# A change to a kernel

A Trainium2 kernel in raw Bass. Each change is traced through the code before it is run; then its result is given, and at the end why.

## The inputs

From the reference program:

~~~python
D_MODEL = 1024
BATCH = 1
SEQ = 512
DEPTH = 1
CHUNK = 64
QBLK = 128
N_MIXERS = 4
N_MEM = 256
ATT_HEADS = 16
ATT_HD = D_MODEL // ATT_HEADS
ML_HEADS = 4
ML_DK = D_MODEL // 2 // ML_HEADS
ML_DV = D_MODEL // ML_HEADS
GLA_HEADS = 4
GLA_DK = D_MODEL // 2 // GLA_HEADS
GLA_DV = D_MODEL // GLA_HEADS
GLA_RANK = 16
GLA_TAU = 16.0
XA_HEADS = 4
XA_HD = D_MODEL // XA_HEADS
D_FF = 2816
CONV_W = 3
DN_ALPHA = (2.0 * DEPTH) ** 0.25
DN_BETA = (8.0 * DEPTH) ** -0.25
LN_EPS = 1e-5
RMS_EPS = 1e-6
FOX_F_BIAS = 2.0
ML_F_BIAS = 3.0
SB_IN = 3 * D_MODEL
FOX_IN = 3 * D_MODEL + ATT_HEADS
ML_WIDTHS = [ML_HEADS * ML_DK, ML_HEADS * ML_DK, ML_HEADS * ML_DV, ML_HEADS * ML_DV, ML_HEADS, ML_HEADS]
GLA_WIDTHS = [GLA_HEADS * GLA_DK, GLA_HEADS * GLA_DK, GLA_HEADS * GLA_DV, GLA_HEADS * GLA_DV, GLA_RANK]
F32 = jnp.float32
HEAD_A = 64
N_HEADS_A = 8
C_A = N_HEADS_A * HEAD_A
R_DECAY = 64
R_ICLR = 64
R_VRES = 32
GN_EPS = HEAD_A * 1e-5
C_B = 512
C_C = 512
N_POOL_GROUPS = 4
def setup_inputs(seed=0):
    out = dict(first_inputs(seed))
    for name, value in second_inputs(seed + 1).items():
        if name != "x":
            out[name + "_2"] = value
    return out
def setup_inputs(seed=0):
    import zlib
    import numpy as np
    out = dict(_drawn_inputs(seed))
    spreads = {}
    factors = {'ffn_conv_b': 4.148,
     'rwkv_w_up_2': 28.766,
     'rwkv_a0_2': 4.333,
     'rwkv_k_k_2': 13.595,
     'rwkv_gn_b_2': 7.606,
     'rwkv_k_a_2': 2.693}
    for name, (base, spread) in spreads.items():
        noise = np.random.default_rng([zlib.crc32(name.encode()), seed]).standard_normal(out[name].shape)
        drawn = base * np.exp(spread * noise) if base else spread * noise
        out[name] = __import__('jax').numpy.asarray(drawn.astype(out[name].dtype))
    for name, factor in factors.items():
        out[name] = (out[name] * factor).astype(out[name].dtype)
    return out
~~~

## The kernel

This version passes the check below. Parts that the changes do not touch are left out, as marked.

~~~python
import numpy as np
from contextlib import ExitStack
import concourse.bass as bass
from concourse import mybir
F32 = mybir.dt.float32
F32R = mybir.dt.float32r
ALU = mybir.AluOpType
ACT = mybir.ActivationFunctionType
P = 128
SEQ = 512
MEM = 256
D = 1024
# ... lines 13 to 15 left out
XA_HEADS = 4
D_FF = 2816
FFB = D_FF // P
NS = SEQ // P
CA = 4
# ... lines 21 to 38 left out
DOWN_UNITS = 3
# ... lines 40 to 49 left out
V_UNITS = [4, 6, 10, 12, 15, 17, 20, 22]
K_UNITS = [7, 25, 27, 30, 32, 35, U0["mem"], U0["mem"] + 1]
V_PAIRS = 4
X_PIECES = [(0, 2), (2, 4), (4, 6), (6, 8)]
VEC_WIDTHS = [("ln_g", 24), ("ln_b", 24), ("ffn_conv", 3 * 2 * FFB), ("ffn_conv_b", 2 * FFB), ("pre", 8), ("post", 8),
              ("mu", 17), ("w0", 4), ("a0", 4), ("k_k", 4), ("k_a", 4), ("r_k", 4), ("gn_w", 4), ("gn_b", 4),
# ... lines 56 to 63 left out
HB = 64
CONST_WIDTHS = [("ident", P), ("mean", P), ("heads", P), ("suffix", P), ("all", P), ("never", P), ("strict", P),
# ... lines 66 to 80 left out
def build_block(nc, w, xT, memT, vec, const, small, pool_count, outT):
    ctx = ExitStack()
    with ctx:
# ... lines 84 to 161 left out
        extra_lo = [at(f"extra_lo{j}", [P, UNIT], kb, F32R) for j, kb in enumerate(EXTRA_AT)]
        extra_stage = [at(f"extra_stage{j}", [P, UNIT], kb) for j, kb in enumerate(EXTRA_AT)]
        extra_hi = [at(f"extra_hi{j}", [P, UNIT], kb + 4, F32R) for j, kb in enumerate(EXTRA_AT)]
        levels = at("levels", [P, len(LEVELS) + 1, HB], 26)
        scan_keep = at("scan_keep", [P, SEQ], 29.5)
        rw_a = at("rw_a", [P, CA, SEQ], A0)
# ... lines 168 to 173 left out
        w_small = at("w_small", [P, 2, SEQ], A0 + 56)
        rw_e = at("rw_e", [P, CA, SEQ], A0 + 60)
        rw_t = at("rw_t", [P, CA, SEQ], A0 + 68)
        lora = at("lora", [P, SEQ], A0 + 84)
        rw_ld = at("rw_ld", [P, CA, SEQ], 80)
        rw_n = at("rw_n", [P, CA, SEQ], 88)
        omm = at("omm", [P, 17], A0 + 88.5)
        rw_b = at("rw_b", [P, CA, SEQ], A0 + 90)
        cen = at("cen", [P, CA, NS], A0 + 88.75)
        oka = at("oka", [P, CA], A0 + 89.5)
        tiny = at("tiny", [P, 1], A0 + 89.75)
        rw_f = at("rw_f", [P, CA, SEQ], 101.5)
# ... lines 186 to 216 left out
        t_hi = [at(f"t_hi{n}", [P, QB, HS], hi, F32R) for n, (hi, lo) in enumerate(T_AT)]
        t_lo = [at(f"t_lo{n}", [P, QB, HS], lo, F32R) for n, (hi, lo) in enumerate(T_AT)]
        t_val = [at(f"t_val{n}", [P, QB, HS], lo) for n, (hi, lo) in enumerate(T_AT)]
        S_AT = (A0 + 88, 24, 28, A0 + 92)
        s_hi = [at(f"s_hi{n}", [P, UNIT // 2], kb, F32R) for n, kb in enumerate(S_AT)]
        s_lo = [at(f"s_lo{n}", [P, UNIT // 2], kb + 2, F32R) for n, kb in enumerate(S_AT)]
        s_val = [at(f"s_val{n}", [P, UNIT // 2], kb + 2) for n, kb in enumerate(S_AT)]
        gates = at("gates", [P, 4, SEQ], A0 + 80)
        bt = at("bt", [P, 4, SEQ], 105.5)
        outs = at("outs", [P, 2, KB, SEQ // 2], 48)
        ps = ctx.enter_context(nc.psum_tensor("ps", [P, 8, 512], F32))
# ... lines 228 to 233 stand in the diff
            return ps[:, 2 + 3 * h:5 + 3 * h, :].rearrange("p b n -> p (b n)")
        def C(name, n=P):
            return con[:, C0[name]:C0[name] + n]
        def V(name, j=0):
            return vcol[:, bass.ds(V0[name] + j, 1)]
        ident = C("ident")
# ... lines 240 to 251 left out
        XO_MEAN, XO_VAR = [6, 4], [7, 5]
# ... lines 253 to 258 left out
        HALF = [slice(0, SEQ // 2), slice(SEQ // 2, SEQ)]
        def xo_cols(n):
            half = XO_PARTS[n][1]
            return slice(0, SEQ) if half is None else HALF[half]
# ... lines 263 to 300 left out
        BEFORE = {s: {n: sum(list(c.values())[:k]) for k, n in enumerate(c)} for s, c in EACH.items()}
        NORMS = {"wo": 0, "xo": 1, "down": 2}
# ... lines 303 to 347 left out
        rw_f_s = sem("rw_f")
        rw_kk_s = sem("rw_kk")
        rw_shifted_s = sem("rw_shifted")
        rw_tanh_s = sem("rw_tanh")
        rw_lora_mm_s = sem("rw_lora_mm")
        rw_sig_s = sem("rw_sig")
        rw_ss_mm_s = sem("rw_ss_mm")
        rw_sqrt_s = sem("rw_sqrt")
        rw_lc_s = sem("rw_lc")
        rw_e_s = sem("rw_e")
        rw_barg_s = sem("rw_barg")
        rw_bmm_s = sem("rw_bmm")
        rw_bonus_s = sem("rw_bonus")
        rw_bcopy_s = sem("rw_bcopy")
# ... lines 362 to 432 left out
        def _(sp):
            sp.dma_start(stage[:, 0, :], w[0]).then_inc(landed[0], 16)
            for a, (k0, k1) in enumerate(X_PIECES):
# ... lines 436 to 494 left out
        def _(pe):
            pe.sem_inc(unit_done, CREDIT)
            def product(out, u, slot, hi, lo, ready=None, blocks=8, k0=0, last_k=None, done=True, between=None):
                pe.wait_ge(wlo_made, 2 * u + 1)
                for k in range(blocks):
                    if k == 4:
                        pe.wait_ge(wlo_made, 2 * u + 2)
                    if between is not None and k in between:
                        between[k]()
                    if ready is not None:
                        pe.wait_ge(*ready(k))
                    if slot is None:
                        wh, wl = unit_hi(u)[:, k * P:(k + 1) * P], unit_lo(u)[:, k * P:(k + 1) * P]
                    else:
                        wh, wl = w_hi[:, slot, k * P:(k + 1) * P], w_lo[:, slot, k * P:(k + 1) * P]
                    first = k0 + k == 0
                    end = k0 + k == (blocks - 1 if last_k is None else last_k)
                    pe.matmul(out, wl, hi(k), start=first, stop=False)
                    pe.matmul(out, wh, lo(k), start=False, stop=False)
                    mm = pe.matmul(out, wh, hi(k), start=False, stop=end)
                if done:
                    mm.then_inc(unit_done, 1)
# ... lines 517 to 542 left out
            def x_rows(k):
                return x_hi[:, k, :]
            def x_rows_lo(k):
# ... lines 546 to 642 left out
            def pair(g):
# ... lines 644 to 648 left out
                product(ps[:, 1, :], u + 1, (u + 1) % RING, x_rows, x_rows_lo)
# ... lines 650 to 664 left out
                product(ps[:, 0, :], u + 3, (u + 3) % RING, x_rows, x_rows_lo,
                        between={5: lambda: later_sums(g, 1), 7: turns})
# ... lines 667 to 680 left out
            product(ps[:, 0, :], U0["wo"] - 1, (U0["wo"] - 1) % RING, x_rows, x_rows_lo)
            def wo_sums():
                for n, (made, key, src) in enumerate(((acc_made, "acc_made", "acc"), (acc2_made, "acc2_made", "acc2"))):
                    pe.wait_ge(made, KB + BEFORE[key]["wo"])
                    pe.matmul(ps[:, 2 + n, :], C("mean"), norm_tile("wo", src)[:], start=True, stop=True).then_inc(sums_done, 1)
# ... lines 686 to 695 left out
            def last_halves(hi, lo):
# ... lines 697 to 711 left out
                for half in range(2):
                    if half:
                        pe.wait_ge(evac, KB + 1 + (EV0["out"] + CREDIT))
                    for n, k in enumerate(PE_TILES):
                        pe.matmul(ps[:, ADD_BANK[half][n], HALF[0]], ident, H[:, k, HALF[half]], start=True, stop=False)
                    for n, k in enumerate(PE_TILES):
                        pe.wait_ge(fin0_s, KB // 2 * half + k // 2 + 1)
                        pe.matmul(ps[:, ADD_BANK[half][n], HALF[0]], ident, Y[:, k, HALF[half]], start=False, stop=True).then_inc(sums_done, 1)
            def half_sums(half):
                o = ps[:, SUM_BANK[half], HALF[0]]
                pe.wait_ge(acc2_made, KB + BEFORE["acc2_made"]["out"])
                pe.matmul(o, C("mean"), acc2[:, HALF[half]], start=True, stop=False)
                pe.wait_ge(sq_made, KB + half + BEFORE["sq_made"]["out"])
                pe.matmul(o, C("mean"), sqv[:, (KB - 1) % 2, HALF[half]], start=False, stop=True).then_inc(sums_done, 1)
            def tile(n, t, hi, lo, between=None):
# ... lines 727 to 731 left out
                product(ps[:, 6 if t == 2 and n != "out" else (u + (n == "wo")) % 2, :], u, u % RING, hi, lo, between=between)
# ... lines 733 to 741 left out
            mem_product(U0["mem"], 4, between={4: wo_sums})
            mem_product(U0["mem"] + 1, 5)
            def xa_scores(h):
# ... lines 745 to 748 left out
                for n, (q, k) in enumerate(((xq_hi, mk_hi), (xq_hi, mk_lo), (xq_lo, mk_hi))):
# ... lines 750 to 765 left out
            def xa_values(h):
# ... lines 767 to 770 left out
                for d in range(2):
                    cols = slice((2 * h + d) * P, (2 * h + d + 1) * P)
                    for n, (v, p) in enumerate(((mv_lo, pT_hi), (mv_hi, pT_hi), (mv_hi, pT_lo))):
# ... lines 774 to 780 left out
            for h in range(XA_HEADS):
                if h == 0:
                    two_products(U0["xq"], x_rows, x_rows_lo, lambda k: (xhi_made, k + 1 + BEFORE["xhi_made"]["wo"]),
                             lambda k: (x_ready, k + 1 + BEFORE["x_ready"]["wo"]))
                for d in range(2 if h else 0):
                    u = U0["xq"] + 2 * h + d
                    pe.wait_ge(evac, EV0["xq"] + 2 * h + d + CREDIT - 1)
                    product(ps[:, u % 2, :], u, u % RING, x_rows, x_rows_lo)
# ... lines 789 to 793 left out
            def xo_sums(half, parts=range(2)):
                for n in parts:
                    made, src, bank = ((acc_made, acc, XO_MEAN[half]), (acc2_made, acc2, XO_VAR[half]))[n]
                    pe.wait_ge(made, BEFORE["acc_made" if n == 0 else "acc2_made"]["xo"] + 8 + 2 * half)
                    pe.matmul(ps[:, bank, HALF[half]], C("mean"), src[:, HALF[half]], start=True, stop=True).then_inc(sums_done, 1)
            def xo_half(t, half, between):
                u, o = U0["xo"] + t, ps[:, XO_BANK[half][t], HALF[half]]
                for k in range(KB):
                    if not half and k % 4 == 0:
                        pe.wait_ge(wlo_made, 2 * u + 1 + k // 4)
                    if k in between:
                        between[k]()
# ... lines 806 to 821 left out
            def halves(u0, banks, key, half, order, ahead):
# ... lines 823 to 832 left out
                for at_n, (n, k) in enumerate(order):
# ... lines 834 to 859 left out
            for l in range(UP_HALVES, UP_BANKS):
                product(ps[:, l, :], U0["up"] + l, (U0["up"] + l) % RING, x_rows, x_rows_lo)
            def up_product(t, i=0):
                pe.wait_ge(ff_conv, UP_TURN * i + (t + 1))
                product(ps[:, t % UP_BANKS, :], UP_TURN * i + (U0["up"] + t), (U0["up"] + t) % RING, x_rows, x_rows_lo)
# ... lines 865 to 869 left out
            def down_tile(t, u, bank, first=False, between=None):
                for c in range(DOWN_UNITS):
                    product(ps[:, bank, :], u + c, (u + c) % RING,
# ... lines 873 to 875 left out
                            between=between if c == DOWN_UNITS - 1 else None)
# ... lines 877 to 884 left out
            def joint_sums():
                for n, (at_n, src) in enumerate(((MU, acc), (VAR, acc2), (GB, acc5), (GY, acc4), (ROOT2, acc3))):
                    pe.wait_ge(acc_made, acc_done(KB - 1, (0, 2, 1, 3, 4)[n]))
                    pe.matmul(joint_place(0, at_n), C("mean"), src[:, HALF[0]], start=True, stop=True).then_inc(sums_done, 1)
            def joint_early():
                for at_n, src in ((MU, acc), (VAR, acc2), (GB, acc5), (GY, acc4), (ROOT2, acc3)):
                    pe.matmul(joint_place(1, at_n), C("mean"), src[:, HALF[1]], start=at_n in (MU, GB, GY), stop=False,
                              skip_group_check=True)
            def joint_late(src, table):
                for at_n, m in table:
                    pe.matmul(joint_place(1, at_n), m, src, start=False, stop=True, skip_group_check=True).then_inc(sums_done, 1)
            def joint_y_sums():
                pe.wait_ge(y_made, BEFORE["y_made"]["down"] + CREDIT + KB + 1)
                joint_late(Y[:, KB - 1, HALF[1]], ((MU, C("mean")), (GB, mean_g[:, 2, :]), (GY, mean_g[:, 1, :])))
            def joint_square_sums():
                pe.wait_ge(sq_made, BEFORE["sq_made"]["down"] + KB + 1)
                joint_late(sqv[:, (KB - 1) % 2, HALF[1]], ((VAR, C("mean")), (ROOT2, mean_g[:, 0, :])))
# ... lines 902 to 915 left out
                    if half:
                        mm.then_inc(unit_done, 1)
                if not half:
                    mm.then_inc(half_tile_s, 1)
            pe.wait_ge(acc_made, BEFORE["acc_made"]["down"] + 1)
            pe.matmul(ps[:, 2, 0:3 * KB], C("mean"), gcol[:, 0:3, :].rearrange("p a n -> p (a n)"), start=True, stop=True).then_inc(sums_done, 1)
# ... lines 922 to 934 stand in the diff
            pe.wait_ge(y_made, BEFORE["y_made"]["down"] + CREDIT + KB)
            joint_early()
            halves(U0["rwkv"], SHIFT_BANK, "pre", 0, FIRST, {FIRST.index((0, 1)): joint_y_sums,
                                 FIRST.index((1, 0)): joint_square_sums,
                                 FIRST.index((2, 0)): lambda: pe.wait_ge(centred, BEFORE["centred"]["down"] + KB),
                                 FIRST.index((3, 0)): lambda: pe.wait_ge(normed, BEFORE["normed"]["down"] + KB),
                                 FIRST.index((4, 0)): lambda: pe.wait_ge(x_scaled, KB)})
# ... lines 942 to 964 stand in the diff
                return tile[rows, j, c * CH:(c + 1) * CH]
            def half(d):
                return slice(HB * d, HB * d + HB)
            def chunk_scores(c, q, bank, n):
                for h in heads_of(q):
                    rows = half(h % 2)
                    o = ps[:, bank + h % 4, :].rearrange("p (a n m) -> p a n m", a=2, n=2)[:, :, n, :]
                    mm = pe.matmul(o, chunk((rw_a, rw_k)[n], h // 2, c, rows),
                                   rw_rkk[rows, h // 2::2 * CA, c * CH:(c + 1) * CH],
# ... lines 974 to 996 left out
            def turn(c):
# ... lines 998 to 1000 left out
                for n, tile in enumerate((rw_a, rw_k, rw_v)):
# ... lines 1002 to 1118 left out
            def level(c, l):
# ... lines 1120 to 1135 left out
                for g in range(2):
# ... lines 1137 to 1143 left out
                    for h in range(4):
                        cols = slice((4 + h) * HB, (5 + h) * HB)
# ... lines 1146 to 1150 left out
            pe.wait_ge(rw_barg_s, CA + 1)
            pe.wait_ge(rw_bcopy_s, 1)
# ... lines 1153 to 1155 left out
            shifted(14, 1)
# ... lines 1157 to 1160 left out
            shifted(15, 1)
            for g in range(2):
                turned_x(0, g)
            shifted(16, 1)
# ... lines 1165 to 1198 left out
            def head_sums(hi, lo):
                for j in range(CA):
                    pe.matmul(ps[:, 4 + j, :], heads_r[:], lo[:, j, :], start=True, stop=False)
                    mm = pe.matmul(ps[:, 4 + j, :], heads_r[:], hi[:, j, :], start=False, stop=True)
                mm.then_inc(gn_mm_s, 1)
# ... lines 1204 to 1206 left out
            head_sums(y_hi, y_lo)
# ... lines 1208 to 1210 left out
            head_sums(sq_hi, sq_lo)
# ... lines 1212 to 1214 left out
            def mix(j):
# ... lines 1216 to 1218 left out
                pe.matmul(ps[:, 2 + j % 2, :], w_small[:, 1, j * P:(j + 1) * P], pld[:, j % 2, :],
                          start=True, stop=True).then_inc(pl_mm_s, 1)
            pe.wait_ge(gn_v_s, 1)
            for j in range(CA):
                for c in range(2):
                    b = U0["pool"] + 2 * j + c
                    pe.wait_ge(evac, EV0["pool"] + 2 * j + c + CREDIT - 1)
                    product(ps[:, b % 2, :], b, b % RING, x_rows, x_rows_lo)
                if j:
                    mix(j - 1)
            def seventh(out, wh, wl, hi, lo, start=False):
                for k in range(QB):
                    cols = slice(k * P, (k + 1) * P)
# ... lines 1232 to 1306 left out
        def _(act):
# ... lines 1308 to 1318 left out
            def take(dst, bank, n, width=SEQ, scale=1.0):
                act.wait_ge(unit_done, n)
                act.activation(dst, ps[:, bank, 0:width], ACT.Copy, scale=scale).then_inc(evac, 1)
# ... lines 1322 to 1328 left out
            act.activation(suffix[:], C("suffix"), ACT.Copy).then_inc(mask_made, 1)
            act.activation(every[:], C("all"), ACT.Copy).then_inc(mask_made, 1)
            act.activation(ident_r[:], ident, ACT.Copy).then_inc(mask_made, 1)
            act.activation(never[:, 0, :], C("never"), ACT.Copy).then_inc(mask_made, 1)
            act.activation(never[:, 1, :], C("never"), ACT.Copy).then_inc(mask_made, 1)
            split_hi(2)
            take(q_sb[:], 1, CREDIT + 1, scale=float(HD_A) ** -0.5)
# ... lines 1336 to 1338 left out
            def take_mem(u, bank, at=MEM):
                act.wait_ge(unit_done, u + CREDIT + 1)
                dst = mem_k[:, K_UNITS.index(u), :] if u in K_UNITS else mem_vT[:, V_UNITS.index(u) % 2, :]
                act.activation(dst, ps[:, bank, at:at + MEM], ACT.Copy).then_inc(evac, 1)
            def pair(g):
                u, last = PAIR_UNIT[g], g == PAIRS - 1
                for h in range(2):
# ... lines 1346 to 1354 left out
                    act.activation(soft[h][:], soft[h][:], ACT.Exp, scale=-1.0).then_inc(sb_ln, 1)
                    act.wait_ge(sb_ln, 3 * (2 * g + h) + 2)
                    act.activation(soft[h][:], soft[h][:], ACT.Ln, bias=1.0).then_inc(sb_ln, 1)
# ... lines 1358 to 1364 left out
                if not last:
                    act.wait_ge(unit_done, u + CREDIT + 2)
                    act.activation(q_hi[:], ps[:, 1, :], ACT.Copy, scale=float(HD_A) ** -0.5)
                    take(q_sb[:], 1, u + CREDIT + 2, scale=float(HD_A) ** -0.5)
# ... lines 1369 to 1406 left out
            def statistics(n, both=True):
# ... lines 1408 to 1411 left out
                act.activation(norm_tile(n, "rstd")[:], norm_tile(n, "rstd")[:], ACT.Ln).then_inc(ln_made, 1)
                act.wait_ge(ln_made, 1 + BEFORE["ln_made"][n])
                act.activation(ps[:, 3, :], norm_tile(n, "rstd")[:], ACT.Exp, scale=-0.5).then_inc(rstd_made, 1)
                if both:
                    split_hi(U0["xq"] + 1 if n == "wo" else U0[n] + UNITS_OF[n] - 1 + AHEAD)
            def scale_shift(n):
                v = KB * NORMS[n]
                with act.Fori(0, KB) as k:
                    act.wait_ge(normed, k + 1 + BEFORE["normed"][n])
                    shift = V("ln_b", v + k)
                    act.activation(x_hi[:, k, :], Y[:, k, :], ACT.Identity, bias=shift).then_inc(xhi_made, 1)
                    act.activation(H[:, k, :], Y[:, k, :], ACT.Identity, bias=shift).then_inc(h_made, 1)
# ... lines 1424 to 1429 left out
            def xa_soft(h):
# ... lines 1431 to 1433 left out
                for t in range(NS):
                    act.activation(prob[:, h % 2, t, :], ps[:, 2 + t // 2, (t % 2) * MEM:(t % 2 + 1) * MEM], ACT.Exp,
                                   bias=soft_max[:, h, t:t + 1], scale=float(D // XA_HEADS) ** -0.5,
# ... lines 1437 to 1468 left out
            def xo_root(half):
                cols = HALF[half]
                act.wait_ge(var_made, half + 1 + BEFORE["var_made"]["xo"])
                act.activation(rstd[:, cols], rstd[:, cols], ACT.Ln).then_inc(ln_made, 1)
                act.wait_ge(ln_made, half + 1 + BEFORE["ln_made"]["xo"])
                act.activation(ps[:, XO_VAR[half], cols], rstd[:, cols], ACT.Exp, scale=-0.5).then_inc(rstd_made, 1)
            def xo_shift(half, k):
                cols, shift = HALF[half], V("ln_b", KB * NORMS["xo"] + k)
                act.wait_ge(normed, KB * half + k + 1 + BEFORE["normed"]["xo"])
                act.activation(x_hi[:, k, cols], Y[:, k, cols], ACT.Identity, bias=shift).then_inc(xhi_made, 1)
                act.activation(H[:, k, cols], Y[:, k, cols], ACT.Identity, bias=shift).then_inc(h_made, 1)
# ... lines 1480 to 1501 left out
            def ff_taken(t, i=0):
# ... lines 1503 to 1505 left out
                act.activation(conv[:, t % UP_BANKS, :], ps[:, t % UP_BANKS, :], ACT.Identity,
                               scale=V("ffn_conv", (4 + t % 2) * FFB + p),
                               bias=V("ffn_conv_b", (t % 2) * FFB + p)).then_inc(evac, 1)
# ... lines 1509 to 1539 left out
            for k in range(KB - 1):
                for c in range(DOWN_UNITS):
                    if c == DOWN_UNITS - 1:
                        down_square(k, slice(0, SEQ), k)
# ... lines 1544 to 1550 left out
            def joint_root(half, n, place):
                at_n = 2 * half + n + 1
                act.wait_ge(var_made, at_n + BEFORE["var_made"]["down"])
                act.activation(rstd[:, HALF[half]], rstd[:, HALF[half]], ACT.Ln).then_inc(ln_made, 1)
                act.wait_ge(ln_made, at_n + BEFORE["ln_made"]["down"])
                act.activation(joint_place(half, place), rstd[:, HALF[half]], ACT.Exp, scale=-0.5).then_inc(rstd_made, 1)
            def h_made_of(half, k):
                act.wait_ge(normed, KB * half + k + 1 + BEFORE["normed"]["down"])
                act.activation(H[:, k, HALF[half]], Y[:, k, HALF[half]], ACT.Identity,
                               bias=V("ln_b", KB * NORMS["down"] + k)).then_inc(h_made, 1)
# ... lines 1561 to 1570 left out
            for k in range(KB):
# ... lines 1572 to 1574 left out
                if k == 0:
                    joint_square(1)
                    act.dma_start(w_small[:], small.rearrange("p (a n) -> p a n", n=SEQ)).then_inc(small_in_s, 16)
# ... lines 1578 to 1595 left out
            def scaled(t):
                b = U0["rwkv"] + t
                dst = rw_rk[:, t - 1, :] if 1 <= t <= 8 else rw_vz[:, t - 9, :] if t else lora[:]
                act.wait_ge(unit_done, b + CREDIT + 1)
                act.activation(dst, ps[:, SHIFT_BANK[t], :], ACT.Identity, scale=omm[:, (t - 1) % 17:(t - 1) % 17 + 1]).then_inc(evac, 1)
            def shifted(t):
                split_hi(U0["rwkv"] + t + 2)
                scaled(t)
            act.wait_ge(rw_cols_s, 3)
            scaled(0)
            act.wait_ge(rw_shifted_s, 1)
# ... lines 1607 to 1625 stand in the diff
            act.activation(rw_L[:], rw_L[:], ACT.Exp, scale=DECAY).then_inc(rw_e_s, 1)
            def key_scaled(j):
                act.wait_ge(rw_shifted_s, 5 + j + 1)
                act.activation(rw_n[:, j, :], rw_k[:, j, :], ACT.Square, scale=V("k_k", j)).then_inc(rw_kk_s, 1)
                act.activation(rw_kk[:, j, :], rw_k[:, j, :], ACT.Identity, scale=V("k_k", j)).then_inc(rw_kk_s, 1)
            shifted(7)
            act.activation(rw_ld[:], rw_ld[:], ACT.Exp, scale=DECAY).then_inc(rw_e_s, 1)
            act.activation(gfac[:], gfac[:], ACT.Exp, scale=DECAY).then_inc(rw_e_s, 1)
            key_scaled(0)
            key_scaled(1)
            shifted(8)
# ... lines 1637 to 1650 stand in the diff
            def scores_taken(c, q, bank):
                act.wait_ge(ch_scored_s, 2 * c + q + 1)
                hs = slice(4 * q, 4 * q + 4)
                act.activation(blk[0:HB, c % 2, hs, 0:HB], ps[HB:P, bank:bank + 4, 2 * P + HB:3 * P], ACT.Copy).then_inc(ch_lower_s, 1)
                act.wait_ge(ch_d_s, 2 * (2 * c + q) + 1)
                act.activation(blk[HB:P, c % 2, hs, :], ps[0:HB, bank:bank + 4, 2 * P:3 * P], ACT.Copy)
# ... lines 1657 to 1700 left out
            def y_taken(c):
                act.wait_ge(ch_ymm_s, c + 1)
                cols = slice(c * CH, (c + 1) * CH)
# ... lines 1704 to 1712 left out
            shifted(14)
            scores_taken(0, 1, 4)
            shifted(15)
            for g in range(2):
                x_first(0, g)
            shifted(16)
# ... lines 1719 to 1757 left out
            act.activation(heads_r[:], C("heads"), ACT.Copy)
# ... lines 1759 to 1766 left out
            for j in range(CA):
                act.activation(rw_L[:, j, :], rw_L[:, j, :], ACT.Identity, bias=V("gn_b", j)).then_inc(gn_act_s, 1)
            act.wait_ge(gn_mm_s, 1)
            act.activation(g_mu[:], ps[:, 4:8, :], ACT.Copy, scale=1.0 / HD_A).then_inc(gn_act_s, 1)
# ... lines 1771 to 1775 left out
            act.activation(g_rs[:], g_rs[:], ACT.Ln).then_inc(gn_act_s, 1)
            act.wait_ge(gn_act_s, CA + 4)
            act.activation(g_rs[:], g_rs[:], ACT.Exp, scale=-0.5).then_inc(gn_act_s, 1)
# ... lines 1779 to 1817 left out
            def pair_hi(u, part):
                slot, cols = u % RING, slice(part * UNIT // 2, (part + 1) * UNIT // 2)
# ... lines 1820 to 1828 left out
            def gate(m, p, d):
                act.wait_ge(st_out_s, 2 * p + d + 3)
                g = gates[:, 2 * (m % 2) + d, :]
                act.activation(g, g, ACT.Sigmoid).then_inc(evac, 1)
            def first_step():
                b = U0["branch"]
                for d in range(2):
                    act.wait_ge(br_taken_s, d + 1)
                    act.wait_ge(unit_done, b + d + CREDIT + 1)
                    act.activation(gates[:, d, :], ps[:, b % 2 if d == 0 else 1 - b % 2, :], ACT.Sigmoid).then_inc(evac, 1)
# ... lines 1839 to 1890 left out
            for j in range(KB - 1):
# ... lines 1892 to 1895 left out
                act.activation(Y[:, j, :], ps[:, b % 2, :], ACT.Identity, scale=V("post", j)).then_inc(evac, 1)
# ... lines 1897 to 1900 left out
            for half in range(2):
# ... lines 1902 to 1907 left out
                act.activation(Y[:, KB - 1, cols], o, ACT.Identity, scale=V("post", KB - 1)).then_inc(evac, 1)
                act.wait_ge(var_made, half + 1 + BEFORE["var_made"]["out"])
                act.activation(rstd[:, cols], rstd[:, cols], ACT.Ln).then_inc(ln_made, 1)
                act.wait_ge(ln_made, half + 1 + BEFORE["ln_made"]["out"])
                act.activation(ps[:, SUM_BANK[half], HALF[0]], rstd[:, cols], ACT.Exp, scale=-0.5).then_inc(rstd_made, 1)
            for half in range(2):
                for n, k in enumerate(PE_TILES):
# ... lines 1915 to 1919 left out
        def _(pool):
            def split_lo(b, i=0, step=0, parts=range(2)):
                for part in parts:
                    cols = slice(part * UNIT // 2, (part + 1) * UNIT // 2)
                    pool.wait_ge(whi_made, 2 * step * i + (2 * b + part + 1))
# ... lines 1925 to 1992 left out
            pool.wait_ge(rw_barg_s, CA)
            pool.wait_ge(rw_e_s, 1)
            for j in range(CA):
                if j == 1:
                    split_lo(U0["rwkv"] + 13)
                pool.tensor_tensor(rw_k[:, j, :], rw_k[:, j, :], rw_e[:, j, :], ALU.mult).then_inc(rw_kt_s, 1)
            for t in range(14, 16):
                split_lo(U0["rwkv"] + t)
            pool.wait_ge(rw_barg_s, CA + 1)
            pool.wait_ge(rw_kt_s, CA)
            pool.wait_ge(rw_bmm_s, CA)
            pool.memset(TF[:], 0.0).then_inc(ch_zero_s, 1)
            pool.memset(scr[:], 0.0).then_inc(ch_zero_s, 1)
            pool.wait_ge(ch_zero_s, 2)
            pool.wait_ge(levels_in_s, 32)
            def level_mask(l):
                return levels[:, l:l + 1, :].to_broadcast([P, 4, HB])
            def t_first(c, g):
                pool.wait_ge(ch_d_s, 2 * (2 * c + g) + 2)
                T = XT[:, c % 2, g, 1, :, :]
                pool.tensor_tensor(T, T, level_mask(len(LEVELS)), ALU.add).then_inc(ch_t0_s, 1)
            def masked(c, l, g):
# ... lines 2015 to 2019 left out
                hs = slice(4 * g, 4 * g + 4)
                pool.tensor_tensor(Mk[:, hs, :], blk[:, c % 2, hs, 0:HB], level_mask(l), ALU.mult).then_inc(ch_mk_s, 1)
            def triangles(c, q):
                pool.wait_ge(ch_m_s, 2 * c + q + 1)
                pool.tensor_tensor(scr[:, 2 * c + q + 1:2 * c + q + 2], scr[:, 0:1], scr[:, 0:1], ALU.mult)
                hs = slice(4 * q, 4 * q + 4)
# ... lines 2026 to 2074 left out
            def pair_lo(p, n):
                u, part, after = ((0, 0, 3), (1, 1, 1), (0, 1, 4), (1, 0, 2))[n]
                b = U0["branch"] + 3 * p
                slot, cols = (b + u) % RING, slice(part * UNIT // 2, (part + 1) * UNIT // 2)
# ... lines 2079 to 2110 left out
            for half in range(2):
                for n, k in enumerate(POOL_TILES):
# ... lines 2113 to 2115 left out
        def _(dve):
# ... lines 2117 to 2123 left out
            for a, (k0, k1) in enumerate(X_PIECES):
                at_a = slice(k0, k1)
# ... lines 2126 to 2131 left out
            for a in range(2):
                at_a = slice(4 * a, 4 * a + 4)
# ... lines 2134 to 2208 left out
            def scale(n, k):
                dve.wait_ge(centred, k + (1 + BEFORE["centred"][n]))
                dve.scalar_tensor_tensor(out=Y[:, k, :], in0=Y[:, k, :], scalar=V("ln_g", KB * NORMS[n] + k), in1=ps[:, 3, :],
                                         op0=ALU.mult, op1=ALU.mult).then_inc(normed, 1)
            def norm(n):
# ... lines 2214 to 2222 left out
                for k in range(KB):
                    scale(n, k)
# ... lines 2225 to 2253 left out
            def xa_parts(h):
                two = slice(2 * h, 2 * h + 2)
# ... lines 2256 to 2263 left out
                two = slice(2 * h * P, (2 * h + 2) * P)
# ... lines 2265 to 2317 left out
            def xo_scale(half, k):
# ... lines 2319 to 2321 left out
                dve.scalar_tensor_tensor(out=y, in0=y, scalar=V("ln_g", KB * NORMS["xo"] + k), in1=ps[:, XO_VAR[half], HALF[half]],
# ... lines 2323 to 2356 left out
            with dve.Fori(0, FFB // 2) as i:
                for j in range(UP_BANKS):
                    p = 2 * i + j // 2
                    tap = lambda c: V("ffn_conv", (2 * c + j % 2) * FFB + p)
# ... lines 2361 to 2378 left out
            for n, c in enumerate((0, 3, 4)):
                ins = dve.tensor_scalar(mean_g[:, n, :], C("mean"), gcol[:, c, KB - 1:KB], None, ALU.mult)
# ... lines 2381 to 2387 left out
            def joint_add(k, cols, n):
                y, sq = Y[:, k, cols], sqv[:, k % 2, cols]
                dve.wait_ge(y_made, n + 1 + CREDIT + BEFORE["y_made"]["down"])
                for j, (t, src, c) in enumerate(((acc, y, None), (acc5, y, 4), (acc2, sq, None), (acc4, y, 3), (acc3, sq, 0))):
# ... lines 2392 to 2394 left out
                    if c is None:
                        ins = dve.tensor_tensor(t[:, cols], t[:, cols], src, ALU.add)
                    else:
                        ins = dve.scalar_tensor_tensor(out=t[:, cols], in0=src, scalar=gcol[:, c, k:k + 1], in1=t[:, cols],
                                                       op0=ALU.mult, op1=ALU.add)
                    ins.then_inc(acc_made, 1)
            for k in range(KB - 1):
                dve.wait_ge(unit_done, U0["down"] + DOWN_UNITS * (k + 1) + CREDIT)
                joint_y(k, slice(0, SEQ), k % 2, k)
                joint_add(k, slice(0, SEQ), k)
# ... lines 2405 to 2434 left out
            def joint_scale(half, k):
                y = Y[:, k, HALF[half]]
                dve.wait_ge(centred, KB * half + k + 1 + BEFORE["centred"]["down"])
                dve.scalar_tensor_tensor(out=y, in0=y, scalar=V("ln_g", KB * NORMS["down"] + k), in1=joint_place(half, ROOT),
                                         op0=ALU.mult, op1=ALU.mult).then_inc(normed, 1)
            def joint_x(half, k):
                dve.wait_ge(h_made, KB * half + k + 1 + BEFORE["h_made"]["down"])
                dve.wait_ge(rstd_made, 2 * half + 2 + BEFORE["rstd_made"]["down"])
                dve.scalar_tensor_tensor(out=Y[:, k, HALF[half]], in0=H[:, k, HALF[half]], scalar=V("pre", k), in1=joint_place(half, ROOT2),
# ... lines 2444 to 2447 left out
            dve.memset(tiny[:], TINY).then_inc(rw_cols_s, 1)
            dve.tensor_scalar(omm[:], vcol[:, V0["mu"]:V0["mu"] + 17], -1.0, 1.0, ALU.mult, ALU.add).then_inc(rw_cols_s, 1)
            dve.tensor_scalar(oka[:], vcol[:, V0["k_a"]:V0["k_a"] + CA], -1.0, 1.0, ALU.mult, ALU.add).then_inc(rw_cols_s, 1)
# ... lines 2451 to 2481 left out
                    joint_block(1, k + 3)
            def shift(t):
                dst = rw_rk[:, t - 1, :] if 1 <= t <= 8 else rw_vz[:, t - 9, :] if t else lora[:]
                dve.wait_ge(evac, t + (EV0["rwkv"] + CREDIT + 1))
                dve.scalar_tensor_tensor(out=dst[:, 1:SEQ], in0=ps[:, SHIFT_BANK[t], 0:SEQ - 1], scalar=V("mu", (t - 1) % 17),
# ... lines 2487 to 2495 stand in the diff
            dve.wait_ge(link_s, chain[0])
            L = rw_L[:].rearrange("p j (c n) -> p j c n", n=CH)
            link(dve.tensor_scalar(cen[:], L[:, :, :, CH - 1], 0.5, None, ALU.mult))
            Lf = rw_L[:].rearrange("p j (c n) -> p (j c) n", n=CH)
            dve.tensor_tensor(Lf, Lf, cen[:].rearrange("p j c -> p (j c)").unsqueeze(2).to_broadcast([P, CA * NS, CH]),
                              ALU.subtract).then_inc(rw_lc_s, 1)
# ... lines 2502 to 2504 left out
            dve.tensor_tensor(rw_ld[:], rw_L[:], rw_ld[:], ALU.subtract).then_inc(rw_lc_s, 1)
            for t in range(6, 9):
                shift(t)
            dve.wait_ge(rw_f_s, CA)
            dve.wait_ge(rw_kk_s, 2 * CA)
            dve.wait_ge(rw_shifted_s, 9)
            link(dve.tensor_tensor(rw_k, rw_k, rw_f[:], ALU.mult))
            for j in range(CA):
                dve.scalar_tensor_tensor(out=rw_t[:, j, :], in0=rw_r[:, j, :], scalar=V("r_k", j), in1=rw_k[:, j, :],
                                         op0=ALU.mult, op1=ALU.mult).then_inc(rw_barg_s, 1)
            shift(9)
            dve.wait_ge(rw_barg_s, CA)
# ... lines 2517 to 2519 left out
            dve.wait_ge(rw_sqrt_s, 2)
            link(dve.scalar_tensor_tensor(out=rw_kk[:], in0=rw_n[:], scalar=1e12, in1=rw_kk[:], op0=ALU.min, op1=ALU.mult))
            link(dve.tensor_tensor(rw_a[:], rw_a[:], rw_kk[:], ALU.mult))
            link(dve.tensor_tensor(rw_a[:], rw_a[:], rw_e[:], ALU.mult))
            link(dve.scalar_tensor_tensor(out=rw_kk[:], in0=rw_kk[:], scalar=-1.0, in1=rw_ld[:], op0=ALU.mult, op1=ALU.mult))
            dve.sem_inc(rw_barg_s, 1)
# ... lines 2526 to 2528 left out
            def lower(c, q, bank):
                dve.wait_ge(ch_scored_s, 2 * c + q + 1)
                for d in range(2):
                    rows = slice(HB * d, HB * d + HB)
                    if d:
                        dve.wait_ge(ch_lower_s, 2 * c + q + 1)
                    dve.tensor_tensor(XT[rows, c % 2, q, 1, :, :], ps[rows, bank:bank + 4, 2 * P + HB * d:2 * P + HB * d + HB],
                                      levels[rows, 0:1, :].to_broadcast([HB, 4, HB]), ALU.mult).then_inc(ch_d_s, 1)
            def bonus(j):
                dve.wait_ge(rw_bcopy_s, 1)
                dve.wait_ge(rw_shifted_s, 13)
                dve.tensor_tensor(rw_L[:, j, :], rw_b[:, j, :], rw_v[:, j, :], ALU.mult).then_inc(rw_bonus_s, 1)
# ... lines 2541 to 2552 left out
            def update_turned(c, l, g):
# ... lines 2554 to 2559 left out
                for d in range(2):
                    rows = slice(HB * d, HB * d + HB)
                    ins = dve.tensor_tensor(TF[rows, 4 * g:4 * g + 4, HB * d:HB * d + HB], XT[rows, c % 2, g, 1, :, :],
                                            ps[rows, 2 + g, 4 * HB:8 * HB].rearrange("p (h n) -> p h n", n=HB), ALU.add)
# ... lines 2564 to 2583 left out
            def conv_out(t):
                B, Cc, Uu = (cb[:, t % 2, n, :] for n in range(3))
                tap = lambda n: V("conv_w", n * CA + t)
# ... lines 2587 to 2616 left out
            for j in range(CA):
                link(dve.scalar_tensor_tensor(out=rw_r[:, j, :], in0=rw_r[:, j, :], scalar=V("gn_w", j), in1=rw_L[:, j, :],
# ... lines 2619 to 2651 left out
            def pool_out(j):
# ... lines 2653 to 2655 left out
                dve.scalar_tensor_tensor(out=B[:, 2, :], in0=ps[:, 2 + j % 2, :], scalar=V("pool_scale", j),
                                         in1=sg[:, j % 2, :], op0=ALU.mult, op1=ALU.mult).then_inc(pl_out_s, 1)
            dve.wait_ge(pooln_in_s, 16)
            for j in range(CA):
                src = cb[:, j % 2, 0, :]
# ... lines 2661 to 2663 left out
                width, cur, n = 1, src, 0
# ... lines 2665 to 2670 left out
                dve.tensor_tensor(pld[:, j % 2, :], pld[:, j % 2, :], src, ALU.subtract).then_inc(pl_pooled_s, 1)
# ... lines 2672 to 2733 left out
            def last_scale(half, i):
                two = slice(2 * i, 2 * i + 2)
# ... lines 2736 to 2738 left out
            for half in range(2):
# ... lines 2740 to 2746 left out
                two = slice(KB - 2, KB)
# ... lines 2748 to 2790 left out
        np.eye(P, dtype=f32), np.full((P, P), 1.0 / D, f32), (r // HD_A == c // HD_A).astype(f32),
# ... lines 2792 to 2813 left out
~~~

## The check

Each version is built for the chip and then run in the instruction-level simulator with its race detector on. The run must end, and the outputs must be finite and agree with the reference within bounds. A version can fail by a data race, a semaphore race, a deadlock, NaN or inf, wrong values, a read of memory that it has not written, or a refusal by the build. The simulator fills memory that was never written with NaN and refuses most reads of bytes that still belong to an earlier tile.

## Change 1, to the kernel above

~~~diff
--- before.py
+++ after.py
@@ -228,6 +228,10 @@
         quarter = ps[:].rearrange("p b (q n) -> p (b q) n", n=HS)
         def s_place(n, p):
             return (0, 1 + p % 2, 3)[n]
+        def LORA_BANK(part, j):
+            return 4 + 2 * (j % 2) + part
+        def SIG_MADE(part, j):
+            return 4 * (j // 2) + 2 * part + j % 2 + 1
         def together(c, l):
             return l == 4 and c < NS - 1 or c > 0 and l in (2, 3)
         def scores(h):
@@ -922,13 +926,13 @@
             down_half(0)
             pe.wait_ge(y_made, KB - 2 + (BEFORE["y_made"]["down"] + CREDIT))
             down_half(1)
-            def shifted(t0, n):
+            def shifted(t0, n, between=None):
                 for t in range(t0, t0 + n):
                     b, bank = U0["rwkv"] + t, SHIFT_BANK[t]
                     before = [x for x in range(t) if SHIFT_BANK[x] == bank]
                     if before:
                         pe.wait_ge(rw_shifted_s, before[-1] + 1)
-                    product(ps[:, bank, :], b, None, x_rows, x_rows_lo)
+                    product(ps[:, bank, :], b, None, x_rows, x_rows_lo, between=between)
             FIRST = [(0, 0), (0, 1), (0, 2), (1, 0), (1, 1), (1, 2)] + [(n, k) for k in range(3, KB) for n in range(2)] +                 [(n, k) for n in range(2, 5) for k in range(KB)]
             SECOND = [(n, k) for k in range(4) for n in range(5)] + [(n, k) for n in range(5) for k in range(4, KB)]
             pe.wait_ge(evac, EV0["rwkv"] + CREDIT)
@@ -942,23 +946,37 @@
             halves(U0["rwkv"], SHIFT_BANK, "pre", 1, SECOND, {})
             pe.wait_ge(small_in_s, 16)
             pe.wait_ge(rw_tanh_s, 1)
-            for part in range(2):
-                for j in range(CA):
-                    if part:
-                        pe.wait_ge(rw_sig_s, j + 1)
-                    pe.matmul(ps[:, 4 + j, :], w_small[64 * part:64 * part + 64, 0, j * P:(j + 1) * P],
-                              lora[64 * part:64 * part + 64, :], start=True, stop=True).then_inc(rw_lora_mm_s, 1)
-            shifted(5, 5)
+            def lora_products(q):
+                for j in (2 * q, 2 * q + 1):
+                    for part in range(2):
+                        rows = slice(64 * part, 64 * part + 64)
+                        mm = pe.matmul(ps[:, LORA_BANK(part, j), :], w_small[rows, 0, j * P:(j + 1) * P], lora[rows, :],
+                                       start=True, stop=True)
+                    mm.then_inc(rw_lora_mm_s, 1)
+            def lora_second():
+                pe.wait_ge(rw_sig_s, 4)
+                lora_products(1)
+            lora_products(0)
+            shifted(5, 1, {5: lora_second})
+            shifted(6, 4)
             pe.wait_ge(rw_sig_s, 8)
-            for j in range(CA):
-                pe.wait_ge(rw_kk_s, 2 * j + 2)
-                pe.matmul(ps[:, 4 + j, :], C("heads"), rw_n[:, j, :], start=True, stop=True).then_inc(rw_ss_mm_s, 1)
-            shifted(10, 1)
+            def head_sums(src, j):
+                for turned in range(2):
+                    for r in (slice(0, 64), slice(64, 128)):
+                        o = slice(64 - r.start, 128 - r.start) if turned else r
+                        mm = pe.matmul(ps[o, 4 + j + turned, :], C("heads")[r, r], src[r, j + turned, :], start=True, stop=True)
+                return mm
+            for j in (0, 2):
+                pe.wait_ge(rw_kk_s, 2 * j + 4)
+                mm = head_sums(rw_n, j)
+            mm.then_inc(rw_ss_mm_s, 1)
+            shifted(10, 2)
             pe.wait_ge(rw_sqrt_s, 1)
-            for j in range(CA):
-                pe.wait_ge(rw_barg_s, j + 1)
-                pe.matmul(ps[:, 4 + j, :], C("heads"), rw_t[:, j, :], start=True, stop=True).then_inc(rw_bmm_s, 1)
-            shifted(11, 3)
+            for j in (0, 2):
+                pe.wait_ge(rw_barg_s, j + 2)
+                mm = head_sums(rw_t, j)
+            mm.then_inc(rw_bmm_s, 1)
+            shifted(12, 2)
             def heads_of(q):
                 return range(4 * q, 4 * q + 4)
             def chunk(tile, j, c, rows=slice(0, P)):
@@ -1607,19 +1625,20 @@
             act.activation(lora[0:64, :], lora[0:64, :], ACT.Tanh).then_inc(rw_tanh_s, 1)
             for t in range(1, 5):
                 scaled(t)
-            for part, (dst, bias) in enumerate(((rw_ld, "w0"), (rw_a, "a0"))):
-                if part:
+            for q in range(2):
+                for part, (dst, bias) in enumerate(((rw_ld, "w0"), (rw_a, "a0"))):
+                    for j in (2 * q, 2 * q + 1):
+                        act.wait_ge(rw_lora_mm_s, j + 1)
+                        act.activation(dst[:, j, :], ps[:, LORA_BANK(part, j), :], ACT.Sigmoid, bias=V(bias, j)).then_inc(rw_sig_s, 1)
+                if not q:
                     split_hi(U0["rwkv"] + 6)
-                for j in range(CA):
-                    act.wait_ge(rw_lora_mm_s, 4 * part + j + 1)
-                    act.activation(dst[:, j, :], ps[:, 4 + j, :], ACT.Sigmoid, bias=V(bias, j)).then_inc(rw_sig_s, 1)
-            for j in range(CA):
-                act.wait_ge(rw_sig_s, CA + j + 1)
-                act.activation(rw_f[:, j, :], rw_a[:, j, :], ACT.Identity, bias=oka[:, j:j + 1],
-                               scale=V("k_a", j)).then_inc(rw_f_s, 1)
             act.preload_act_table_set("natural_log_exp_and_others")
             shifted(5)
             shifted(6)
+            for j in range(CA):
+                act.wait_ge(rw_sig_s, SIG_MADE(1, j))
+                act.activation(rw_f[:, j, :], rw_a[:, j, :], ACT.Identity, bias=oka[:, j:j + 1],
+                               scale=V("k_a", j)).then_inc(rw_f_s, 1)
             act.wait_ge(rw_lc_s, 2)
             act.activation(rw_e[:], rw_L[:], ACT.Exp, scale=-DECAY).then_inc(rw_e_s, 1)
             act.wait_ge(rw_e_s, 1)
@@ -1637,14 +1656,19 @@
             key_scaled(2)
             key_scaled(3)
             shifted(9)
-            act.wait_ge(rw_ss_mm_s, CA)
-            act.activation(rw_n[:], ps[:, 4:8, :], ACT.Ln, bias=tiny[:]).then_inc(rw_sqrt_s, 1)
+            act.wait_ge(rw_ss_mm_s, 1)
+            act.activation(rw_n[:, 0::2, :], ps[:, 4:8:2, :], ACT.Ln, bias=tiny[:])
+            act.activation(rw_n[0:64, 1::2, :], ps[64:128, 5:8:2, :], ACT.Ln, bias=tiny[64:128])
+            act.activation(rw_n[64:128, 1::2, :], ps[0:64, 5:8:2, :], ACT.Ln, bias=tiny[0:64]).then_inc(rw_sqrt_s, 1)
             act.wait_ge(rw_sqrt_s, 1)
             act.activation(rw_n[:], rw_n[:], ACT.Exp, scale=-0.5).then_inc(rw_sqrt_s, 1)
             shifted(10)
-            act.wait_ge(rw_bmm_s, CA)
-            act.activation(rw_b[:], ps[:, 4:8, :], ACT.Copy).then_inc(rw_bcopy_s, 1)
-            for t in range(11, 14):
+            shifted(11)
+            act.wait_ge(rw_bmm_s, 1)
+            act.activation(rw_b[:, 0::2, :], ps[:, 4:8:2, :], ACT.Copy)
+            act.activation(rw_b[0:64, 1::2, :], ps[64:128, 5:8:2, :], ACT.Copy)
+            act.activation(rw_b[64:128, 1::2, :], ps[0:64, 5:8:2, :], ACT.Copy).then_inc(rw_bcopy_s, 1)
+            for t in range(12, 14):
                 shifted(t)
             def blocks(bank, a, b):
                 return ps[:, bank, a:b].rearrange("p (h n) -> p h n", n=HB)
@@ -2487,9 +2511,9 @@
                                          in1=dst[:, 1:SEQ], op0=ALU.mult, op1=ALU.add).then_inc(rw_shifted_s, 1)
             for t in range(5):
                 shift(t)
-            dve.wait_ge(rw_sig_s, 4)
             dve.wait_ge(levels_in_s, 32)
             for j in range(CA):
+                dve.wait_ge(rw_sig_s, SIG_MADE(0, j))
                 dve.tensor_tensor_scan(rw_L[:, j, :], scan_keep[:], rw_ld[:, j, :], 0.0, ALU.mult, ALU.add).then_inc(link_s, 1)
             shift(5)
             chain[0] += CA
~~~

### Trace

1. The hunks in order.
- Hunk 1 adds `LORA_BANK(part, j)` (banks 4 to 7) and `SIG_MADE(part, j)` (counts 1 to 8).
- Hunk 2 gives PE's `shifted` a `between` argument.
- Hunk 3 regroups the LoRA products (`rw_lora_mm_s`, `rw_sig_s`), replaces the two head-sum loops with 64x64 matmuls, and changes `rw_ss_mm_s` and `rw_bmm_s`. It also moves shifted unit 11.
- Hunk 4 reorders ACT's sigmoids and moves the `rw_f` activations behind `shifted(6)`.
- Hunk 5 changes ACT's reads of the head sums into `rw_n` and `rw_b`, with new waits, and moves `shifted(11)`.
- Hunk 6 makes DVE wait per `j` on `rw_sig_s` before each scan.

2. LoRA banks: does a second product overwrite a bank still being read?
- `4 + 2 * (j % 2) + part` gives j=0: 4, 5; j=1: 6, 7; j=2: 4, 5; j=3: 6, 7.
- `lora_second` has `pe.wait_ge(rw_sig_s, 4)`. ACT's q=0 pass makes exactly four increments, in the order (0,0), (0,1), (1,0), (1,1).
- Those four are the reads of banks 4, 6, 5, 7, so every bank is read before reuse.
- The two parts use row groups 0 and 64. The Trainium skill's PSUM page warns that different row tiles must not write one bank × quadrant together; here the parts have separate banks, 4 against 5 and 6 against 7. Closed.

3. `SIG_MADE(part, j) = 4 * (j // 2) + 2 * part + j % 2 + 1`.
- Part 0, j=0..3: 1, 2, 5, 6. Part 1: 3, 4, 7, 8.
- ACT emits q=0: 1, 2 for `rw_ld`, then 3, 4 for `rw_a`; q=1: 5, 6 then 7, 8. The counts agree.
- DVE waits 1, 2, 5, 6 before its scans of `rw_ld`. ACT waits 3, 4, 7, 8 before reading `rw_a`. PE's `rw_sig_s` wait of 8 is the total.

4. `rw_lora_mm_s`: the increment sits after the `part` loop, inside the `j` loop, so there are four increments.
- ACT waits `j + 1`, at most 4. The increment hangs on part 1's matmul, and the skill's TensorE page states that MATMULs complete in program order, so part 0 is done as well.
- Can PE and ACT block each other? PE does `lora_products(0)`, reaching 2. ACT makes four sigmoids on counts 1 and 2. PE, at k=5 of unit 5, passes its wait for 4 and issues j=2, 3. ACT continues. No cycle appears here.

5. Moving `rw_f` behind ACT's `shifted(6)`: DVE waits `rw_f_s, CA` only after its own `shift(6)` to `shift(8)`. ACT reaches `rw_f` after `shifted(6)`, needing units 5 and 6 and no `rw_f` consumer. It then waits `rw_lc_s, 2`, which DVE reaches before its `rw_f_s` wait. No cycle.

6. New head-sum matmuls: are they legal and disjoint?
- j=0, turned=0: bank 4, rows 0:64 to output 0:64 and rows 64:128 to output 64:128. turned=1: bank 5, rows 0:64 to output 64:128 and rows 64:128 to output 0:64.
- Two row tiles write the same bank but in different quadrants. j=2 uses banks 6 and 7 the same way.
- `C("heads")[r, r]` is a 64x64 diagonal block on the same start partition as `src[r, ...]`. The diagonal block of `r // HD_A == c // HD_A` is all ones, so the sum over a head is kept.
- ACT reads 4 and 6 straight into j = 0, 2. It reads banks 5 and 7 from `ps[64:128]` into `rw_n[0:64]`, and the opposite half likewise, which undoes the turn. `tiny[64:128]` matches the input partitions.
- PE's later `def head_sums(hi, lo)` rebinds the name only after the new one has been called.

7. `rw_ss_mm_s`: the increment is after the loop, so the count is 1. ACT's wait is changed from `CA` to 1. PE's waits `2 * j + 4` are 4 and 8, and `key_scaled` makes two increments per j, total 8. Every printed wait for this semaphore agrees.

8. `rw_bmm_s`: the new lines are
`for j in (0, 2):` / `pe.wait_ge(rw_barg_s, j + 2)` / `mm = head_sums(rw_t, j)` and then, outside the loop, `mm.then_inc(rw_bmm_s, 1)`.
- PE waits `rw_barg_s` for 2 and 4; DVE's `r_k` loop gives four. That passes.
- The semaphore thus rises 0 to 1, once. The removed loop incremented once per j, ending at 4.
- ACT's wait was changed to `act.wait_ge(rw_bmm_s, 1)`.
- Is there another waiter? The Pool queue has, in lines that no hunk touches:
`pool.wait_ge(rw_barg_s, CA + 1)`, `pool.wait_ge(rw_kt_s, CA)`, `pool.wait_ge(rw_bmm_s, CA)`.
- `CA = 4`, so Pool asks for 4 where the printed increments end at 1. The increments that formerly made 4 were precisely the replaced loop's; no printed line makes the other three.

9. What hangs behind that Pool wait: `pool.memset(TF[:], 0.0).then_inc(ch_zero_s, 1)`, `pool.memset(scr...)`, and then `t_first`, `masked` and the later `split_lo` work. `ch_t0_s` and `ch_mk_s` are incremented there. Pool can never pass, since an instruction stream does not step over its wait. The block cannot end even if the other engines ran on.

10. Does anything earlier fail?
- Unit 11 moved before the bonus sums: PE runs unit 11 after 10, while ACT runs `shifted(11)` before reading the bonus. DVE's products for `rw_barg_s` precede its `shift(9)`, and no new cross-wait arises.
- The `rw_n` Exp waits `rw_sqrt_s` 1, posted by the last of three Ln activations on ACT's strict FIFO; the earlier two carry no increment. ACT queues strictly in order per the skill, and the last Ln follows both, so this is at most a lesser risk.
- PE's reuse of banks 4 to 7 for the bonus waits `rw_sqrt_s, 1`, posted by the same last Ln.
- `SHIFT_BANK` is in left-out lines. For the head sums and the bonus, the former code already used banks 4 to 7 between these same units, except for unit 11, whose bank stays unseen.

11. Weighing. The arithmetic, bank turns and sigmoid counts trace through cleanly. The `rw_bmm_s` count is wrong on every schedule: the supply is 1 and Pool's demand is 4. The remaining doubts are only possible faults. The forecast is that Pool stands at its wait for ever and the run does not end.

Verdict before the run: it deadlocks (chance of passing: 4 in 100).

### Result

The version deadlocked.

~~~text
DeadlockException: Deadlock detected!
simulate(): machine quiescent with 64 timeline(s) still parked — deadlock:
  core 0 I-10438: parked on SemWait { wait: SyncWait { sync_type: semaphore, id: 197, ant_name: Some("ch_x0mm"), wait_mode: sem_ge_imm, wait_value: Some(1), wait_reg: None }, receive_overhead_ns: 8 }
  core 0 I-11948: parked on SemWait { wait: SyncWait { sync_type: semaphore, id: 184, ant_name: Some("rw_bmm"), wait_mode: sem_ge_imm, wait_value: Some(4), wait_reg: None }, receive_overhead_ns: 35 }
[cut]
~~~

## Trying a fix

Step 8 of the trace found this fault. The message's instruction I-11948 is parked on `rw_bmm` with wait value 4, which is Pool's `pool.wait_ge(rw_bmm_s, CA)`, against a supply of one increment. The `ch_x0mm` wait for 1 likely starves behind it; the rest of the message is cut.

~~~diff
--- before.py
+++ after.py
@@ -2025,5 +2025,5 @@
             pool.wait_ge(rw_barg_s, CA + 1)
             pool.wait_ge(rw_kt_s, CA)
-            pool.wait_ge(rw_bmm_s, CA)
+            pool.wait_ge(rw_bmm_s, 1)
             pool.memset(TF[:], 0.0).then_inc(ch_zero_s, 1)
             pool.memset(scr[:], 0.0).then_inc(ch_zero_s, 1)
~~~

PE's single increment hangs on the last bonus matmul, and matmuls complete in order, so a count of 1 covers all eight reads of `rw_t` before Pool's memsets. No other printed wait on `rw_bmm_s` asks for more. The risks are a race that the deadlock hid: ACT's Ln activations without an increment before the Exp of `rw_n`, the copies into `rw_b`, or the unseen bank of unit 11. Those make the pass likely but not sure. Chance of passing: 77 in 100.

The patched version passed the check.

The pass confirms that the count of 1 ends the deadlock, with no race reported. The patch cures the fault and gives up nothing of the change: Pool still waits for the last bonus matmul. Supplying four increments on PE, with ACT's wait put back to `CA`, would be another place. That `ch_x0mm` starved behind Pool was a guess at left-out lines, which the pass fits. No run tested a hunk alone, and the patched version was not run on a chip.

## Why change 1 failed

The deciding rule comes from the code: a `wait_ge` cannot be met when all the increments of its semaphore sum to less than its count. Before the change, PE's loop made one increment for each of the `CA` values of `j`, so Pool's count was met exactly. A chip would hang too, since the Trainium skill's page on hangs lists unsatisfiable semaphore waits as a cause; not run.

The trace in hindsight. The verdict before the run was right. Steps 8 and 9 decided it, and both hold: the first counts supply against demand, the second follows Pool's stalled queue. Step 10 left `SHIFT_BANK` open for unit 11. The patched version keeps that move and the three-part Ln reads, so its pass settles those doubts for the simulator only. Steps 4, 5 and 10 argued the absence of other cycles partly over left-out lines, which the same pass supports.

To carry over. When a change merges several semaphore increments into one, list every wait on that semaphore on every engine, those outside the diff included, and compare each count with the new total.
